# A change to a kernel

A Trainium2 kernel in raw Bass. Each change is traced through the code before it is run; then its result is given, and at the end why.

## The inputs

From the reference program:

~~~python
D_MODEL = 1024
BATCH = 1
SEQ = 256
DEPTH = 2
GRID_W = 64
CTX_LEN = 256
N_MIXERS = 2
N_ATTN_LAYERS = (DEPTH + 1) // 2
N_HGRN_LAYERS = DEPTH // 2
EPS = 1e-6
HEAD_DIM = 64
N_HEADS = D_MODEL // HEAD_DIM
N_KV_HEADS = 4
GROUP = N_HEADS // N_KV_HEADS
WINDOW = 128
BLOCK = 128
ROPE_THETA = 10000.0
ATTN_IN_W = (N_HEADS + 2 * N_KV_HEADS) * HEAD_DIM
HG_EXPAND = 128
HG_HEADS = D_MODEL // HG_EXPAND
HG_DK = HG_EXPAND
HG_DV = D_MODEL // HG_HEADS
HG_DF = HG_HEADS * HG_DK
HG_CHUNK = 32
HG_SPLITS = [HG_DF, 2 * HG_DF, 3 * HG_DF, 3 * HG_DF + D_MODEL]
HG_IN_W = 3 * HG_DF + 2 * D_MODEL
D_FF = 2816
CONV_W = 3
SWA_HEADS = 8
SWA_KV_HEADS = 2
SWA_HEAD_DIM = 64
SWA_WINDOW = 128
SWA_BLOCK = 128
GLA_HEADS = 4
GLA_DK = D_MODEL // 2 // GLA_HEADS
GLA_DV = D_MODEL // GLA_HEADS
GLA_GATE_RANK = 16
GLA_TAU = 16.0
GLA_CHUNK = 64
SWA_Q_W = SWA_HEADS * SWA_HEAD_DIM
SWA_KV_W = SWA_KV_HEADS * SWA_HEAD_DIM
GLA_K_W = GLA_HEADS * GLA_DK
GLA_V_W = GLA_HEADS * GLA_DV
def setup_inputs(seed=0):
    out = dict(first_inputs(seed))
    for name, value in second_inputs(seed + 1).items():
        if name != "x":
            out[name + "_2"] = value
    return out
def setup_inputs(seed=0):
    import zlib
    import numpy as np
    out = dict(_drawn_inputs(seed))
    spreads = {}
    factors = {'norm1_g': 3.311,
     'attn_q_gain': 8.0,
     'attn_k_gain': 8.0,
     'attn_sink': 8.0,
     'hgrn_o_gain': 4.027,
     'hgrn_lb_logits': 4.58,
     'ffn_conv_b': 7.127,
     'ffn1_norm_2': 4.309,
     'mix_norm_2': 3.1,
     'swa_q_norm_2': 8.0,
     'swa_k_norm_2': 8.0,
     'swa_sinks_2': 58.551,
     'gla_gate_bias_2': 3.032,
     'gla_out_norm_2': 6.448,
     'ffn2_norm_2': 5.189}
    for name, (base, spread) in spreads.items():
        noise = np.random.default_rng([zlib.crc32(name.encode()), seed]).standard_normal(out[name].shape)
        drawn = base * np.exp(spread * noise) if base else spread * noise
        out[name] = __import__('jax').numpy.asarray(drawn.astype(out[name].dtype))
    for name, factor in factors.items():
        out[name] = (out[name] * factor).astype(out[name].dtype)
    return out
~~~

## The kernel

This version passes the check below. Parts that the changes do not touch are left out, as marked.

~~~python
import math
from contextlib import ExitStack
import numpy as np
import concourse.bass as bass
from concourse import mybir
F32 = mybir.dt.float32
F32R = mybir.dt.float32r
ALU = mybir.AluOpType
ACT = mybir.ActivationFunctionType
AX_X = mybir.AxisListType.X
P = 128
D = 1024
KD = D // P
T = 256
TT = T // P
# ... lines 16 to 19 left out
HD = 64
NEG = -1.0e30
SCALE = HD ** -0.5
LEVELS = [1, 2, 4, 8, 16, 32, 64]
NL = len(LEVELS) + 1
HG_HEADS = 8
GLA_HEADS = 4
GLA_TAU = 16.0
GLA_RANK = 16
X, C = 0, 1
RAW, RING = 4, 4
SLAB = HALF * P
AHEAD = RING
# ... lines 33 to 138 left out
        qa, ka, va, qb, kb, vb, rb, lr, ga, gb = (w[:, i:j] for i, j in zip(cut[:-1], cut[1:]))
# ... lines 140 to 247 left out
def build(nc, dram, out):
    slabs, panels, start, ada = plan()
    freed, first_tile = tile_plan(start, len(slabs))
    with ExitStack() as ctx:
# ... lines 252 to 254 left out
        def sem(name):
            return ctx.enter_context(nc.semaphore(name))
        raw = [sb(f"raw{n}", [P, 2, SLAB]) for n in range(RAW)]
        w_hi = [sb(f"w_hi{n}", [P, SLAB], F32R) for n in range(RING)]
        w_lo = [sb(f"w_lo{n}", [P, SLAB], F32R) for n in range(RING)]
        res = [sb("res_x", [P, KD, T]), sb("res_c", [P, KD, T])]
        h_hi = sb("h_hi", [P, KD, T], F32R)
        h_lo = sb("h_lo", [P, KD, T], F32R)
        h_fp = sb("h_fp", [P, KD, T])
# ... lines 264 to 269 left out
        lb = sb("lb", [P, 4, KD])
# ... lines 271 to 275 left out
        gate = [sb(f"gate{n}", [P, T]) for n in range(2)]
# ... lines 277 to 281 left out
        def K(name, cols=None):
            at, width = CON[name]
            return con[:, at:at + (cols or width)]
# ... lines 285 to 289 left out
        psum = [ctx.enter_context(nc.psum_tensor(f"bank{n}", [P, 512], F32)) for n in range(8)]
        NORM, ADA, SUMS, TURN = 4, 5, 6, 7
# ... lines 292 to 297 left out
        lo_ready = sem("lo_ready")
        slab_used = sem("slab_used")
        freed_v = sem("freed_v")
        freed_a = sem("freed_a")
# ... lines 302 to 322 left out
        def freed_by(o):
            who, n = freed[o]
            return (freed_v if who == "v" else freed_a), n
        def load(sp, p, i=0, laps=0):
            array, row, count, s, width = panels[p]
            if p >= RAW:
# ... lines 329 to 331 left out
                else:
                    sp.wait_ge(lo_ready, prev[3] + prev[2] + i * 2 * RAW)
# ... lines 334 to 337 left out
        def split_hi(act, k, i=0):
# ... lines 339 to 343 left out
            if k >= RING:
                act.wait_ge(slab_used, k - RING + 1 + i * 8)
            act.activation(w_hi[k % RING][:, 0:width], raw[p % RAW][:, place, 0:width], ACT.Copy)\
                .then_inc(hi_ready, 1)
        def split_lo(dve, k, i=0):
            if k >= len(slabs):
                return
            p, place, width = slabs[k]
            dve.wait_ge(hi_ready, k + 1 + i * 8)
            dve.tensor_tensor(w_lo[k % RING][:, 0:width], raw[p % RAW][:, place, 0:width],
                              w_hi[k % RING][:, 0:width], ALU.subtract).then_inc(lo_ready, 1)
        def three(pe, out_ap, a_hi, a_lo, b_hi, b_lo, start, stop):
            pe.matmul(out_ap, a_hi, b_hi, start=start, stop=False)
            pe.matmul(out_ap, a_hi, b_lo, start=False, stop=False)
            return pe.matmul(out_ap, a_lo, b_hi, start=False, stop=stop)
        def multiply(pe, k, o, hi, lo, blocks=KD, first=True, last=True, k0=0, i=0, lap=4, norm=None):
            pe.wait_ge(lo_ready, k + 1 + i * lap)
            bank = psum[o % 4][:, 0:T]
            for b in range(blocks):
                w = slice(b * P, (b + 1) * P)
                if norm is not None:
                    pe.wait_ge(h_ready, KD * norm + b + 1)
# ... lines 366 to 371 stand in the diff
        def multiply_tokens(pe, k, o, part, groups=4, width=256, norm=None):
            pe.wait_ge(lo_ready, k + 1)
            for t in range(TT):
                for b in range(groups):
                    f = part * groups + b
                    w = slice(b * width, (b + 1) * width)
                    tok = slice(t * P, (t + 1) * P)
                    if norm is not None:
                        pe.wait_ge(h_ready, KD * norm + f + 1)
                    mm = three(pe, psum[(o + t) % 4][:, 0:width], h_hi[:, f, tok], h_lo[:, f, tok],
                               w_hi[k % RING][:, w], w_lo[k % RING][:, w],
                               f == 0, f == KD - 1)
            mm.then_inc(slab_used, 1)
        ADA_PARTS = [(0, ADA_FIRST), (ADA_FIRST, ADA_QKV), (ADA_FIRST + ADA_QKV, ADA_ATT)]
        ADA_BANK = [psum[ADA], psum[ADA], psum[3]]
        def ada_pe(pe, part, first, count):
            at, panels_ = ADA_PARTS[part]
            for n in range(first, first + count):
# ... lines 390 to 392 left out
                for b in range(4):
                    k = 4 * (n % 2) + b
                    mm = pe.matmul(ADA_BANK[part][0:panels_, :], c_wide[:, k, shift_:shift_ + panels_],
                                   raw[p % RAW][:, b // 2, (b % 2) * 512:(b % 2 + 1) * 512],
                                   start=n == 0 and b == 0, stop=n == panels_ - 1 and b == 3)
                mm.then_inc(ada_used, 1)
        def ada_turn_pe(pe, part):
            rows = ADA_PARTS[part][1]
            pe.wait_ge(ada_rows, part + 1)
            for q in range(4):
                mm = pe.transpose(ADA_BANK[part][:, q * rows:(q + 1) * rows],
                                  conv[q // 2][0:rows, (q % 2) * P:(q % 2 + 1) * P], K("ident")[0:rows, 0:rows])
            mm.then_inc(ada_turned, 1)
        def ada_dve(dve, link, part):
# ... lines 407 to 409 left out
            for half in range(2):
                ins = dve.tensor_copy(conv[half][0:rows, :], ADA_BANK[part][0:rows, half * T:(half + 1) * T])
            ins.then_inc(ada_rows, 1)
            dve.wait_ge(ada_turned, part + 1)
            for q in range(4):
# ... lines 415 to 417 left out
                ins = dve.tensor_tensor(into, sums, ada_bias.unsqueeze(2).to_broadcast([P, (end - first) // 4, 2]), ALU.add)
            link(ins)
            for layer in range(2):
                for n, (gains_, chunk) in enumerate(((norm1, 1), (norm2, 4))):
                    if first <= 48 * layer + 8 * chunk < end:
                        for t in (X, C):
                            ins = dve.scalar_tensor_tensor(mod_g[:, layer, n, t, :], mod[:, layer, 8 * chunk:8 * chunk + 8, t],
                                                           1.0, gains_[:, layer, :], ALU.add, ALU.mult)
            ins.then_inc(mod_ready, 1)
            dve.wait_ge(mod_ready, part + 1)
        def norm_act(act, n, t, base_freed, shift, s_before, mod_parts=None):
# ... lines 429 to 432 left out
            for k in range(KD):
                if base_freed is None:
                    act.wait_ge((x_in, ctx_in)[t], 16)
                else:
                    act.wait_ge(*freed_by(base_freed + k))
                act.activation(h_fp[:, k, :], res[t][:, k, :], ACT.Square).then_inc(sq_ready, 1)
            act.wait_ge(norm_sum, n + 1)
            act.activation(rms[:], psum[NORM][:, 0:T], ACT.Sqrt, bias=eps[:], scale=1.0 / D).then_inc(rms_ready, 1)
            if s_before:
                act.wait_ge(slab_used, s_before)
            if mod_parts:
                act.wait_ge(mod_ready, mod_parts)
            for k in range(KD):
                act.wait_ge(h_fp_ready, KD * n + k + 1)
                if shift is None:
                    act.activation(h_hi[:, k, :], h_fp[:, k, :], ACT.Copy).then_inc(h_hi_ready, 1)
                else:
                    act.activation(h_hi[:, k, :], h_fp[:, k, :], ACT.Identity, bias=shift(k)).then_inc(h_hi_ready, 1)
        def norm_pe(pe, n):
            for k in range(KD):
                pe.wait_ge(sq_ready, KD * n + k + 1)
                mm = pe.matmul(psum[NORM][:, 0:T], K("ones"), h_fp[:, k, :], start=k == 0, stop=k == KD - 1)
# ... lines 455 to 486 left out
        def ffn_up_act(act, phase, n_ffn, conv_layer, j, f, i, i8=0):
# ... lines 488 to 495 left out
            else:
                act.wait_ge(freed_v, freed[o - 4][1] + 1 + i8 * 8)
                act.activation(conv[j % 2][:], psum[o % 4][:, 0:T], ACT.Identity, scale=conv_w[:, conv_layer, f, 1:2],
                               bias=conv_b[:, conv_layer, f:f + 1] if isinstance(f, int) else
# ... lines 500 to 506 left out
            act.activation(act_hi[:, f, :], prod[j % 2][:], ACT.Copy).then_inc(act_hi_ready, 1)
        def ffn_up_dve(dve, phase, n_ffn, conv_layer, j, f, i, i8=0):
# ... lines 509 to 511 left out
            if conv_layer is not None:
# ... lines 513 to 516 left out
                dve.scalar_tensor_tensor(cv[:, 1:T], g[:, 0:T - 1], conv_w[:, conv_layer, f, 0:1], cv[:, 1:T],
                                         ALU.mult, ALU.add).then_inc(conv_2, 1)
                dve.wait_ge(conv_2, nc_ + 1 + four)
                dve.scalar_tensor_tensor(cv[:, 0:T - 1], g[:, 1:T], conv_w[:, conv_layer, f, 2:3], cv[:, 0:T - 1],
                                         ALU.mult, ALU.add).then_inc(conv_3, 1)
            split_lo(dve, s + AHEAD, i8)
            dve.wait_ge(slab_used, s + 2 + i8 * 8)
# ... lines 524 to 539 left out
        def residual_dve(dve, phase, t, gain, halves=1):
            s0, o0 = start[phase], first_tile[phase]
            for j in range(KD):
                dve.wait_ge(slab_used, s0 + halves * (j + 1))
                dve.scalar_tensor_tensor(res[t][:, j, :], psum[(o0 + j) % 4][:, 0:T], gain(j), res[t][:, j, :],
                                         ALU.mult, ALU.add).then_inc(freed_v, 1)
                for k in range(halves):
                    split_lo(dve, s0 + halves * j + k + AHEAD)
        def linear_pe(pe, phase, hi, lo, ready=None):
            s0, o0 = start[phase], first_tile[phase]
            for j in range(KD):
                bank_free(pe, o0 + j)
                if ready:
                    ready(j)
                multiply(pe, s0 + j, o0 + j, hi, lo)
# ... lines 555 to 572 left out
        att_v = sb("att_v", [P, 2 * TT, 2 * P])
        att_o = sb("att_o", [P, 2 * TT, D])
        probs = [h_fp[:, 4 + 2 * n:6 + 2 * n, :].rearrange("p a b -> p (a b)") for n in range(2)]
        att_sq = prod
        att_root = gate
        probs_t = [sb(f"probs_t{n}", [P, 4, P]) for n in range(2)]
        close()
        region()
        hg_v = sb("hg_v", [P, TT, D])
        hg_s = res[C][:].rearrange("p h (d v) -> p h d v", d=2)
        hg_sq = sb("hg_sq", [P, T])
# ... lines 584 to 590 stand in the diff
        hg_p = [[sb(f"hg_p{d}{n}", [P, T]) for n in range(2)] for d in range(2)]
        hg_r = [sb(f"hg_r{d}", [P, T]) for d in range(2)]
        hg_u = [sb(f"hg_u{n}", [P, T]) for n in range(2)]
        hg_w = [sb(f"hg_w{n}", [P, T]) for n in range(2)]
        hg_a = [sb(f"hg_a{n}", [P, TT, P]) for n in range(2)]
        hg_kt = h_fp[:, 4:6, :].rearrange("p a (b q) -> p (a b) q", q=P)
        close()
# ... lines 598 to 603 left out
        swa_v = sb("swa_v", [P, TT, P])
        swa_sq = [sb(f"swa_sq{n}", [P, T]) for n in range(2)]
        swa_root = [sb(f"swa_root{n}", [P, T]) for n in range(2)]
        swa_o = sb("swa_o", [P, TT, 4 * P])
        swa_p = [sb(f"swa_p{n}", [P, T]) for n in range(2)]
        swa_pt = [sb(f"swa_pt{n}", [P, TT, P]) for n in range(2)]
# ... lines 610 to 616 left out
        gl_v = sb("gl_v", [P, TT, D])
# ... lines 618 to 638 left out
        p_ready = sem("p_ready")
        esink_ready = sem("esink_ready")
        pt_done = sem("pt_done")
        pt_ready = sem("pt_ready")
        o_done = sem("o_done")
        o_out = sem("o_out")
        ot_done = sem("ot_done")
# ... lines 646 to 651 stand in the diff
        kd_ready = sem("kd_ready")
        kd_ready_b = sem("kd_ready_b")
        kt_done = sem("kt_done")
        kt_ready = sem("kt_ready")
# ... lines 656 to 661 stand in the diff
        lin_sq = sem("lin_sq")
        lin_sum = sem("lin_sum")
        lin_rms = sem("lin_rms")
        lin_norm = sem("lin_norm")
        lin_gated = sem("lin_gated")
        lin_hi = sem("lin_hi")
        lin_ready = sem("lin_ready")
# ... lines 669 to 676 left out
        r_set = sem("r_set")
# ... lines 678 to 683 left out
        def nsink_dve(dve, link):
            link(dve.tensor_scalar(nsink[:, 0:16], V("sink"), -1.0, None, ALU.mult))
            link(dve.tensor_scalar(nsink[:, 16:32], V("swa_sink"), -1.0, None, ALU.mult))
        def qk_pe(pe, phase, tiles, dst, swap, n0, r0, sq, norm, ada_first=None):
            s0, o0 = start[phase], first_tile[phase]
            for m in range(tiles + 2):
                if m < tiles:
                    bank_free(pe, o0 + m)
                    multiply(pe, s0 + m, o0 + m, h_hi, h_lo, norm=norm if m == 0 else None)
# ... lines 693 to 701 left out
                if m >= 2 and swap:
                    pe.wait_ge(*freed_by(o0 + m - 2))
                    if r0 + m - 2:
                        pe.wait_ge(turn_free, r0 + m - 2)
                    pe.matmul(psum[TURN][:, 0:T], K(swap), dst(m - 2), start=True, stop=True).then_inc(qk_turn, 1)
        def qk_act(act, phase, tiles, n0, sq, root):
            s0, o0 = start[phase], first_tile[phase]
            for m in range(tiles + 1):
                n = n0 + m
                if m < tiles:
                    act.wait_ge(slab_used, s0 + m + 1)
# ... lines 713 to 715 left out
                if m >= 1:
                    act.wait_ge(qk_sum, n)
                    if m >= 3:
                        act.wait_ge(*freed_by(o0 + m - 3))
                    act.activation(root[(n - 1) % 2][:], psum[SUMS][:, 0:T], ACT.Sqrt, bias=eps[:],
                                   scale=1.0 / HD).then_inc(qk_rms, 1)
                if m < tiles:
                    split_hi(act, s0 + m + AHEAD)
        def qk_dve(dve, link, phase, tiles, dst, gain, cos, sin, n0, r0, root):
            s0, o0 = start[phase], first_tile[phase]
            for m in range(tiles + 2):
                if 1 <= m <= tiles:
                    n = n0 + m - 1
                    dve.wait_ge(qk_rms, n + 1)
                    if m >= 2:
                        dve.wait_ge(*freed_by(o0 + m - 2))
                    link(dve.reciprocal(rstd[:], root[n % 2][:]))
                    dve.scalar_tensor_tensor(dst(m - 1), psum[(o0 + m - 1) % 4][:, 0:T], gain(m - 1), rstd[:],
                                             ALU.mult, ALU.mult).then_inc(freed_v, 1)
                if m >= 2 and cos:
                    dve.wait_ge(*freed_by(o0 + m - 2))
# ... lines 737 to 743 left out
        def att_pe(pe, units, u0, o_last, probs_, probs_t_, n_in, with_ada=False):
# ... lines 745 to 747 left out
            for m in range(len(units) + 2):
                if m < len(units):
# ... lines 750 to 755 left out
                    mm = pe.matmul(bank[:, 0:keys], q, k, start=True, stop=True, skip_group_check=bool(masks))
# ... lines 757 to 771 left out
                if m >= 2:
# ... lines 773 to 777 left out
                    for b in range(len(v)):
                        mm = pe.matmul(psum[m % 2][:, 0:HD], probs_t_[m % 2][:, b, :], v[b], start=b == 0,
                                       stop=b == len(v) - 1)
                    mm.then_inc(o_done, 1)
        def att_act(act, units, u0, probs_, probs_t_):
            for m in range(len(units) + 1):
                if m < len(units):
# ... lines 785 to 790 left out
                    act.activation(probs_[m % 2][:, 0:keys], psum[4 + m % 2][:, 0:keys], ACT.Exp, bias=ntop4[:, col],
                                   scale=SCALE, accum_out=sums4[:, col]).then_inc(p_ready, 1)
                    act.activation(esink4[:, col], ntop4[:, col], ACT.Exp, bias=units[m][4]).then_inc(esink_ready, 1)
# ... lines 794 to 820 left out
        def turn_pe(pe, o, tiles, u_end, n0):
            pe.wait_ge(o_out, u_end)
            for f in range(tiles):
                if n0 + f >= 2:
                    pe.wait_ge(ot_ready, n0 + f - 1)
                for t in range(TT):
                    mm = pe.transpose(psum[f % 2][:, t * P:(t + 1) * P], o[:, t, f * P:(f + 1) * P], K("ident"))
                mm.then_inc(ot_done, 1)
        def turn_act(act, hi, tiles, n0):
            for f in range(tiles):
                act.wait_ge(ot_done, n0 + f + 1)
                act.activation(hi[:, f, :], psum[f % 2][:, 0:T], ACT.Copy).then_inc(ot_hi, 1)
        def turn_dve(dve, hi, lo, tiles, n0):
            for f in range(tiles):
                dve.wait_ge(ot_hi, n0 + f + 1)
                dve.tensor_tensor(lo[:, f, :], psum[f % 2][:, 0:T], hi[:, f, :], ALU.subtract).then_inc(ot_ready, 1)
        STEPS = [1, 2, 4, 8, 16, 32, 64, 128]
        NSTEP = len(STEPS)
        done = {"b": 0, "f": 0}
        def decay_step(eng, way, p, r, m, heads=False):
            signal = decay_f if way == "f" else decay_b
            shape = "p h (b c m) -> p (h b) c m" if heads else "p (b c m) -> p b c m"
            pv, rv = (x.rearrange(shape, c=2, m=m) for x in (p, r))
            near, far, end = (0, 1, m - 1) if way == "f" else (1, 0, 0)
            blocks = pv.shape[1]
            for x, side, other in ((rv, near, far), (pv, far, near)):
                eng.tensor_tensor(x[:, :, side, :], x[:, :, side, :],
                                  pv[:, :, other, end:end + 1].to_broadcast([P, blocks, m]), ALU.mult)\
                    .then_inc(signal, 1)
                done[way] += 1
                eng.wait_ge(signal, done[way])
        def decay_f_step(dve, p, r, m, heads=False):
            decay_step(dve, "f", p, r, m, heads)
        def decay_b_step(pool, p, r, m):
            decay_step(pool, "b", p, r, m)
        def values_pe(pe, phase, first_slab, groups, o, norm=None):
            s0 = start[phase] + first_slab
            for g in range(groups):
                bank_free(pe, o + 2 * g)
                bank_free(pe, o + 2 * g + 1)
                for part in range(2):
                    multiply_tokens(pe, s0 + 2 * g + part, o + 2 * g, part, norm=norm if g == 0 else None)
        def values_act(act, phase, first_slab, groups, o, dst):
            s0 = start[phase] + first_slab
            for g in range(groups):
                act.wait_ge(slab_used, s0 + 2 * g + 2)
                for t in range(TT):
                    act.activation(dst[:, t, g * 256:(g + 1) * 256], psum[(o + 2 * g + t) % 4][:, 0:256], ACT.Copy)\
# ... lines 869 to 937 stand in the diff
            for k in range(8):
# ... lines 939 to 967 stand in the diff
            q = hg_q[n % 2]
# ... lines 969 to 974 stand in the diff
                    other = 1 - c if l == 8 else c
                    u = (q if l == 0 else hg_u[l % 2])[:, other * P:(other + 1) * P]
                    mm = pe.matmul(psum[4 + a % 2][:, c * P:(c + 1) * P], hg_w[l % 2][:, c * P:(c + 1) * P], u,
                                   start=True, stop=True)
                mm.then_inc(a_done, 1)
            if 1 <= l:
                a = LV * h + l - 1
                pe.wait_ge(a_ready, a + 1)
                if l == 1 and h:
                    pe.wait_ge(lin_norm, h)
                for c in range(TT):
                    to = 1 - c if l - 1 == 8 else c
                    mm = pe.matmul(psum[SUMS][:, to * P:(to + 1) * P], hg_v[:, c, h * P:(h + 1) * P],
                                   hg_a[a % 2][:, c, :], start=l == 1 and c == 0, stop=False, skip_group_check=True)
# ... lines 989 to 994 stand in the diff
                mm.then_inc(pv_done, 1)
        def hgx_sum_pe(pe, h):
            pe.wait_ge(lin_sq, h + 1)
            if h:
                pe.wait_ge(lin_rms, h)
            pe.matmul(psum[TURN][:, 0:T], K("ones"), hg_sq[:], start=True, stop=True).then_inc(lin_sum, 1)
        def hgx_pe(pe):
            phase = "hg_x"
# ... lines 1003 to 1028 stand in the diff
                    dve.wait_ge(pv_done, 10 * h)
                link(dve.memset(rf[:], 1.0))
                dve.tensor_tensor(hg_w[0][:], kf[:], kb[:], ALU.add).then_inc(uw_ready, 1)
# ... lines 1032 to 1055 stand in the diff
                if a >= 2:
                    dve.wait_ge(pv_done, 10 * ((a - 2) // LV) + (a - 2) % LV + 1)
                at = psum[4 + a % 2][:, 0:T].rearrange("p (c t) -> p c t", t=P)
                if l - 1 == 8:
                    ins = dve.tensor_copy(hg_a[a % 2][:], at)
                else:
                    mask = K("both")[:, (l - 1) * P:l * P].unsqueeze(1).to_broadcast([P, TT, P])
                    ins = dve.tensor_tensor(hg_a[a % 2][:], at, mask, ALU.mult)
                ins.then_inc(a_ready, 1)
        def hgx_out_dve(dve, link, h):
# ... lines 1066 to 1068 left out
            dve.scalar_tensor_tensor(conv[0][:], psum[SUMS][:, 0:T], V("o_gain"), rstd[:], ALU.mult, ALU.mult)\
                .then_inc(lin_norm, 1)
            dve.wait_ge(lin_norm, h + 1)
            dve.tensor_tensor(prod[0][:], conv[0][:], hg_g[n % 2][:], ALU.mult).then_inc(lin_gated, 1)
            dve.wait_ge(lin_hi, h + 1)
            dve.tensor_tensor(hg_o_lo[:, h, :], prod[0][:], hg_o_hi[:, h, :], ALU.subtract).then_inc(lin_ready, 1)
        def hgx_dve(dve, link):
# ... lines 1076 to 1096 stand in the diff
            s0, o0 = start[phase], first_tile[phase]
            act.wait_ge(state_done, HG_HEADS)
            values_act(act, phase, 0, 4, o0, hg_v)
            for h in range(HG_HEADS + 1):
                n = HG_HEADS + h
                if h < HG_HEADS:
                    for part in range(4):
                        k = 8 + 4 * h + part
                        if part < 2:
                            hg_forget_act(act, s0 + k, o0 + k, n, part)
                        else:
                            act.wait_ge(slab_used, s0 + k + 1)
                            if h >= 2:
                                act.wait_ge(pv_done, 10 * (h - 1))
                                act.wait_ge(lin_gated, h - 1)
                            dst = hg_q if part == 2 else hg_g
                            act.activation(dst[n % 2][:], psum[(o0 + k) % 4][:, 0:T], ACT.Silu).then_inc(freed_a, 1)
                        if h >= 2 and part == 0:
                            hgx_out_act(act, h - 2)
                        split_hi(act, s0 + k + AHEAD)
                if h == HG_HEADS:
                    hgx_out_act(act, h - 2)
                    hgx_out_act(act, h - 1)
        def hgx_out_act(act, h):
            act.wait_ge(pv_done, 10 * h + 10)
            act.activation(hg_sq[:], psum[SUMS][:, 0:T], ACT.Square).then_inc(lin_sq, 1)
            act.wait_ge(lin_sum, h + 1)
            act.activation(hg_root[:], psum[TURN][:, 0:T], ACT.Sqrt, bias=eps[:], scale=1.0 / P).then_inc(lin_rms, 1)
            act.wait_ge(lin_gated, h + 1)
            act.activation(hg_o_hi[:, h, :], prod[0][:], ACT.Copy).then_inc(lin_hi, 1)
# ... lines 1127 to 1142 stand in the diff
        def gla_pe(pe, n):
            phase = f"b{n}_gla"
            s0, o0 = start[phase], first_tile[phase]
            for m in range(9):
                bank_free(pe, o0 + m)
                multiply(pe, s0 + m, o0 + m, h_hi, h_lo)
                if m == 1:
                    pe.wait_ge(*freed_by(o0))
                    for h in range(GLA_HEADS):
                        w = V("gla_gate")[0:GLA_RANK, (GLA_HEADS * n + h) * P:(GLA_HEADS * n + h + 1) * P]
                        mm = pe.matmul(psum[4 + h // 2][:, (h % 2) * T:(h % 2 + 1) * T], w, gl_lr[0:GLA_RANK, :],
                                       start=True, stop=True)
                    mm.then_inc(z_done, 1)
            values_pe(pe, phase, 9, 4, o0 + 9)
            for o in range(o0 + 13, o0 + 17):
                pe.wait_ge(*freed_by(o))
            for j in range(UG + 1):
                if j < UG:
# ... lines 1161 to 1163 left out
                    if l:
                        pe.wait_ge(uw_ready, 10 * HG_HEADS + DG * n + j - 1)
                        pe.wait_ge(w_ready, DG * n + j - 1)
                    else:
                        pe.wait_ge(*freed_by(o0 + 8))
                        pe.wait_ge(z_min, GLA_HEADS * (n + 1))
                    if j >= 2:
                        pe.wait_ge(a_ready, LV * HG_HEADS + a - 1)
                    for h in range(GLA_HEADS):
# ... lines 1173 to 1176 left out
                        mm = pe.matmul(psum[4 + j % 2][:, h * P:(h + 1) * P], w, u, start=True, stop=True)
                    mm.then_inc(a_done, 1)
                if j >= 1:
# ... lines 1180 to 1182 left out
                    pe.wait_ge(a_ready, LV * HG_HEADS + a + 1)
                    for f in range(2 * GLA_HEADS):
                        mm = pe.matmul(psum[f // 2][:, (f % 2) * T + to * P:(f % 2) * T + (to + 1) * P],
                                       gl_v[:, c, f * P:(f + 1) * P], gl_a[(j - 1) % 2][:, f // 2, :],
                                       start=j == 1 and f % 2 == 0, stop=j == UG, skip_group_check=True)
                    mm.then_inc(pv_done, 1)
            for h in range(GLA_HEADS):
# ... lines 1190 to 1192 left out
                for d in range(2):
                    mm = pe.matmul(psum[SUMS][:, 0:T], K("ones"), gl_sq[h % 2][:, d * T:(d + 1) * T], start=d == 0,
                                   stop=d == 1)
                mm.then_inc(lin_sum, 1)
            pe.wait_ge(lin_norm, HG_HEADS + 2 * GLA_HEADS * (n + 1))
        def gla_act(act, n):
            phase = f"b{n}_gla"
            s0, o0 = start[phase], first_tile[phase]
            for m in range(9):
                split_hi(act, s0 + m + AHEAD)
                if m == 2:
                    act.wait_ge(z_done, n + 1)
                    for h in range(GLA_HEADS):
                        act.activation(gl_r[:, h, :], psum[4 + h // 2][:, (h % 2) * T:(h % 2 + 1) * T], ACT.Abs,
                                       bias=V("gla_bias")[:, GLA_HEADS * n + h:GLA_HEADS * n + h + 1]).then_inc(z_abs, 1)
                    act.wait_ge(z_abs, GLA_HEADS * (n + 1))
                    act.activation(gl_r[:], gl_r[:], ACT.Exp, scale=-1.0).then_inc(z_exp, 1)
                    act.wait_ge(z_exp, 2 * n + 1)
                    act.activation(gl_r[:], gl_r[:], ACT.Ln, bias=1.0).then_inc(z_ln, 1)
                    act.wait_ge(z_sub, n + 1)
                    act.activation(gl_p[:], gl_p[:], ACT.Exp, scale=1.0 / GLA_TAU).then_inc(z_exp, 1)
            values_act(act, phase, 9, 4, o0 + 9, gl_v)
            for h in range(GLA_HEADS):
                v = HG_HEADS + GLA_HEADS * n + h
                act.wait_ge(pv_done, 10 * HG_HEADS + UG * (n + 1))
# ... lines 1218 to 1230 left out
        def gla_dve(dve, link, n):
            phase = f"b{n}_gla"
            s0, o0 = start[phase], first_tile[phase]
            for m in range(9):
                dve.wait_ge(slab_used, s0 + m + 1)
                bank = psum[(o0 + m) % 4][:, 0:T]
                if m == 0:
                    ins = dve.tensor_copy(gl_lr[:], bank)
# ... lines 1239 to 1436 left out
        def _(pe):
# ... lines 1438 to 1469 left out
            for n in range(2):
# ... lines 1471 to 1476 left out
                bank_free(pe, o)
                bank_free(pe, o + 1)
# ... lines 1479 to 1483 left out
                linear_pe(pe, f"b{n}_r", h_hi, h_lo)
# ... lines 1485 to 1490 left out
        def _(act):
# ... lines 1492 to 1495 left out
            act.activation(lb[:, 0:2, :], lb[:, 0:2, :], ACT.Exp).then_inc(lb_exp, 1)
            for k in range(AHEAD):
                split_hi(act, k)
            for t in (X, C):
# ... lines 1500 to 1502 left out
                for k in (10, 11):
                    split_hi(act, start[phase] + k + AHEAD)
            for t in (X, C):
                att_act(act, ATT[t], N_ATT * t, probs, probs_t)
                turn_act(act, h_hi, KD, KD * t)
                for k in range(KD):
                    split_hi(act, start["attn_out_" + "xc"[t]] + k + AHEAD)
            for t in (X, C):
                phase = "ffn0_" + "xc"[t]
                norm_act(act, 2 + t, t, first_tile["attn_out_" + "xc"[t]], shift(0, 1, t), start[phase])
                ffn_up(act, ffn_up_act, phase, t, 0)
# ... lines 1514 to 1520 stand in the diff
                split_hi(act, start["hg_out"] + k + AHEAD)
            norm_act(act, 6, X, first_tile["hg_out"], shift(1, 1, X), start["ffn1"])
            ffn_up(act, ffn_up_act, "ffn1", 2, 1)
            ffn_down_act(act, "ffn1")
            before = "ffn1_down"
            for n in range(2):
# ... lines 1527 to 1531 left out
                split_hi(act, start[f"b{n}_swa"] + 5 + AHEAD)
# ... lines 1533 to 1537 left out
                for k in range(KD):
                    split_hi(act, start[f"b{n}_out"] + k + AHEAD)
# ... lines 1540 to 1544 left out
        def _(dve):
            steps = [0]
            def link(ins):
                steps[0] += 1
                ins.then_inc(v_step, 1)
                dve.wait_ge(v_step, steps[0])
# ... lines 1551 to 1554 left out
            both = V("lb", "p (l k) -> p l k", dict(l=2))
            link(dve.tensor_tensor(lb[:, 2, :], both[:, 0, :], both[:, 1, :], ALU.max))
            for n in range(2):
                ins = dve.tensor_tensor(lb[:, n, :], both[:, n, :], lb[:, 2, :], ALU.subtract)
            ins.then_inc(lb_top, 1)
# ... lines 1560 to 1571 left out
            for t in (X, C):
# ... lines 1573 to 1577 left out
                dve.wait_ge(slab_used, start[phase] + 12)
                for j in range(TT):
                    ins = dve.tensor_copy(att_v[:, TT * t + j, :], psum[(first_tile[phase] + 10 + j) % 4][:, 0:T])
                    ins.then_inc(freed_v, 1)
# ... lines 1582 to 1647 left out
~~~

## The check

Each version is built for the chip and then run in the instruction-level simulator with its race detector on. The run must end, and the outputs must be finite and agree with the reference within bounds. A version can fail by a data race, a semaphore race, a deadlock, NaN or inf, wrong values, a read of memory that it has not written, or a refusal by the build. The simulator fills memory that was never written with NaN and refuses most reads of bytes that still belong to an earlier tile. The race detector takes semaphore waits and drains, with what follows from them, as order. Queue order serves between TensorE's matmuls and transposes, except in the row-tile case below; on another engine it does not order a compute instruction's write after an earlier compute instruction's read, whatever the distance. It also counts as data races, when nothing orders them, two engines on one PSUM bank and 32-partition quadrant, reads included; two matmuls from different row tiles of one tiling mode into one bank and quadrant; and two Pool instructions in which different Q7 cores both read or both write the same 16 partitions, the cores being counted from each operand's start partition. A wait on an engine's compute instruction covers its earlier compute instructions. Most reads of SBUF or PSUM bytes last written under another tensor's name are refused, padding included.

## Change 1, to the kernel above

~~~diff
--- before.py
+++ after.py
@@ -366,6 +366,15 @@
                 mm = three(pe, bank, w_hi[k % RING][:, w], w_lo[k % RING][:, w], hi[:, k0 + b, :], lo[:, k0 + b, :],
                            first and b == 0, last and b == blocks - 1)
             mm.then_inc(slab_used, 1)
+        def multiply_half(pe, k, o, hi, lo, half):
+            if half == 0:
+                pe.wait_ge(lo_ready, k + 1)
+            for b in range(half * KD // 2, (half + 1) * KD // 2):
+                w = slice(b * P, (b + 1) * P)
+                mm = three(pe, psum[o % 4][:, 0:T], w_hi[k % RING][:, w], w_lo[k % RING][:, w], hi[:, b, :], lo[:, b, :],
+                           b == 0, b == KD - 1)
+            if half:
+                mm.then_inc(slab_used, 1)
         def bank_free(pe, o):
             if o >= 4:
                 pe.wait_ge(*freed_by(o - 4))
@@ -584,7 +593,6 @@
         hg_root = sb("hg_root", [P, T])
         hg_o_hi = sb("hg_o_hi", [P, KD, T], F32R)
         hg_o_lo = sb("hg_o_lo", [P, KD, T], F32R)
-        hg_sig = [[h_fp[:, 2 * d + n, :] for n in range(2)] for d in range(2)]
         hg_q = [sb(f"hg_q{n}", [P, T]) for n in range(2)]
         hg_g = [sb(f"hg_g{n}", [P, T]) for n in range(2)]
         hg_k = [[sb(f"hg_k{d}{n}", [P, T]) for n in range(2)] for d in range(2)]
@@ -646,6 +654,7 @@
         ot_hi = sem("ot_hi")
         ot_ready = sem("ot_ready")
         sig_ready = sem("sig_ready")
+        p_set = sem("p_set")
         f_ready = sem("f_ready")
         decay_b = sem("decay_b")
         decay_f = sem("decay_f")
@@ -656,6 +665,7 @@
         state_done = sem("state_done")
         state_ready = sem("state_ready")
         uw_ready = sem("uw_ready")
+        uw_ready_b = sem("uw_ready_b")
         a_done = sem("a_done")
         a_ready = sem("a_ready")
         pv_done = sem("pv_done")
@@ -869,69 +879,72 @@
                         .then_inc(freed_a, 1)
                 for part in range(2):
                     split_hi(act, s0 + 2 * g + part + AHEAD)
+        def hg_decays(d, n):
+            return gate[d] if n < HG_HEADS and n % 2 else hg_r[d]
         def hg_forget_act(act, s, o, n, d):
+            h, u = n % HG_HEADS, 2 * n + d
             act.wait_ge(slab_used, s + 1)
-            if n >= 2:
-                act.wait_ge(f_ready, n - 1)
-            act.activation(hg_sig[d][n % 2], psum[o % 4][:, 0:T], ACT.Sigmoid).then_inc(freed_a, 1)
+            if 2 <= n < HG_HEADS + 2:
+                act.wait_ge((kd_ready, kd_ready_b)[d], n - 1)
+            elif n >= 2:
+                act.wait_ge(pv_done, 10 * (h - 1))
+            p = hg_p[d][n % 2]
+            act.activation(p[:], psum[o % 4][:, 0:T], ACT.Sigmoid).then_inc(freed_a, 1)
+            act.wait_ge(*freed_by(o))
+            act.activation(p[:], p[:], ACT.Identity, scale=lb[:, 3, h:h + 1], bias=lb[:, 2, h:h + 1]).then_inc(p_set, 1)
+            act.wait_ge(p_set, u + 1)
+            act.activation(hg_k[d][n % 2][:], p[:], ACT.Identity, scale=-1.0, bias=1.0).then_inc(f_ready, 1)
         def hgc_pe(pe):
             phase = "hg_c"
             s0, o0 = start[phase], first_tile[phase]
             values_pe(pe, phase, 0, 4, o0, norm=4)
             for h in range(HG_HEADS + 1):
-                if h < HG_HEADS:
-                    for d in range(2):
+                g = h - 1
+                for d in range(2):
+                    if h < HG_HEADS:
                         k = 8 + 2 * h + d
                         bank_free(pe, o0 + k)
                         multiply(pe, s0 + k, o0 + k, h_hi, h_lo)
-                if h >= 1:
-                    g = h - 1
-                    pe.wait_ge(kd_ready, g + 1)
-                    pe.wait_ge(kd_ready_b, g + 1)
-                    if g:
-                        pe.wait_ge(kt_ready, g)
-                    for d in range(2):
-                        for t in range(TT):
-                            mm = pe.transpose(psum[TURN][:, (2 * d + t) * P:(2 * d + t + 1) * P],
-                                              hg_r[d][:, t * P:(t + 1) * P], K("ident"))
-                    mm.then_inc(kt_done, 1)
-                    pe.wait_ge(kt_ready, g + 1)
-                    if g:
-                        pe.wait_ge(state_ready, g)
-                    for d in range(2):
-                        for t in range(TT):
-                            mm = pe.matmul(psum[SUMS][:, d * P:(d + 1) * P], hg_kt[:, 2 * d + t, :],
-                                           hg_v[:, t, g * P:(g + 1) * P], start=t == 0, stop=t == TT - 1)
-                    mm.then_inc(state_done, 1)
+                    if h >= 1 and d == 0:
+                        pe.wait_ge(kd_ready, g + 1)
+                        pe.wait_ge(kd_ready_b, g + 1)
+                        if g:
+                            pe.wait_ge(kt_ready, g)
+                        for way in range(2):
+                            for t in range(TT):
+                                mm = pe.transpose(psum[TURN][:, (2 * way + t) * P:(2 * way + t + 1) * P],
+                                                  hg_decays(way, g)[:, t * P:(t + 1) * P], K("ident"))
+                        mm.then_inc(kt_done, 1)
+                    if h >= 1 and d == 1:
+                        pe.wait_ge(kt_ready, g + 1)
+                        if g:
+                            pe.wait_ge(state_ready, g)
+                        for way in range(2):
+                            for t in range(TT):
+                                mm = pe.matmul(psum[SUMS][:, way * P:(way + 1) * P], hg_kt[:, 2 * way + t, :],
+                                               hg_v[:, t, g * P:(g + 1) * P], start=t == 0, stop=t == TT - 1)
+                        mm.then_inc(state_done, 1)
         def hgc_act(act):
             phase = "hg_c"
             s0, o0 = start[phase], first_tile[phase]
             values_act(act, phase, 0, 4, o0, hg_v)
             for h in range(HG_HEADS + 1):
-                if h < HG_HEADS:
-                    for d in range(2):
+                g = h - 1
+                for d in range(2):
+                    if h < HG_HEADS:
                         k = 8 + 2 * h + d
                         hg_forget_act(act, s0 + k, o0 + k, h, d)
                         split_hi(act, s0 + k + AHEAD)
-                if h >= 1:
-                    g = h - 1
-                    act.wait_ge(kt_done, g + 1)
-                    if g:
-                        act.wait_ge(state_done, g)
-                    act.activation(hg_kt, psum[TURN][:].rearrange("p (b q) -> p b q", q=P), ACT.Copy)\
-                        .then_inc(kt_ready, 1)
-                    act.wait_ge(state_done, g + 1)
-                    act.activation(hg_s[:, g, :, :], psum[SUMS][:, 0:2 * P].rearrange("p (d v) -> p d v", v=P), ACT.Copy)\
-                        .then_inc(state_ready, 1)
-        def hg_start_head(dve, link, h, n, o_f, o_b):
-            if 2 <= n < HG_HEADS + 2:
-                dve.wait_ge(kd_ready_b, min(n - 1, HG_HEADS))
-            for d, o in ((0, o_f), (1, o_b)):
-                dve.wait_ge(*freed_by(o))
-                link(dve.tensor_scalar(hg_p[d][n % 2][:], hg_sig[d][n % 2], lb[:, 3, h:h + 1], lb[:, 2, h:h + 1],
-                                       ALU.mult, ALU.add))
-                ins = dve.tensor_scalar(hg_k[d][n % 2][:], hg_p[d][n % 2][:], -1.0, 1.0, ALU.mult, ALU.add)
-            ins.then_inc(f_ready, 1)
+                    if h >= 1 and d == 0:
+                        act.wait_ge(kt_done, g + 1)
+                        if g:
+                            act.wait_ge(state_done, g)
+                        act.activation(hg_kt, psum[TURN][:].rearrange("p (b q) -> p b q", q=P), ACT.Copy)\
+                            .then_inc(kt_ready, 1)
+                    if h >= 1 and d == 1:
+                        act.wait_ge(state_done, g + 1)
+                        act.activation(hg_s[:, g, :, :], psum[SUMS][:, 0:2 * P].rearrange("p (d v) -> p d v", v=P),
+                                       ACT.Copy).then_inc(state_ready, 1)
         def hgc_dve(dve, link):
             phase = "hg_c"
             s0, o0 = start[phase], first_tile[phase]
@@ -939,29 +952,30 @@
                 split_lo(dve, s0 + k + AHEAD)
             for h in range(HG_HEADS):
                 k = 8 + 2 * h
-                hg_start_head(dve, link, h, h, o0 + k, o0 + k + 1)
-                dve.wait_ge(f_ready, h + 1)
-                if h:
-                    dve.wait_ge(kt_done, h)
-                link(dve.memset(hg_r[0][:], 1.0))
+                p, decays = hg_p[0][h % 2][:], hg_decays(0, h)[:]
+                if h >= 2:
+                    dve.wait_ge(kt_done, h - 1)
+                link(dve.memset(decays, 1.0))
+                dve.wait_ge(f_ready, 2 * h + 1)
                 for m in STEPS[:4]:
-                    decay_f_step(dve, hg_p[0][h % 2][:], hg_r[0][:], m)
+                    decay_f_step(dve, p, decays, m)
                 split_lo(dve, s0 + k + AHEAD)
                 for m in STEPS[4:]:
-                    decay_f_step(dve, hg_p[0][h % 2][:], hg_r[0][:], m)
-                dve.tensor_tensor(hg_r[0][:], hg_r[0][:], hg_k[0][h % 2][:], ALU.mult).then_inc(kd_ready, 1)
+                    decay_f_step(dve, p, decays, m)
+                dve.tensor_tensor(decays, decays, hg_k[0][h % 2][:], ALU.mult).then_inc(kd_ready, 1)
                 split_lo(dve, s0 + k + 1 + AHEAD)
         def hgc_pool(pool):
             for h in range(HG_HEADS):
-                pool.wait_ge(f_ready, h + 1)
-                if h:
-                    pool.wait_ge(kt_done, h)
-                pool.memset(hg_r[1][:], 1.0).then_inc(r_set, 1)
+                decays = hg_decays(1, h)[:]
+                if h >= 2:
+                    pool.wait_ge(kt_done, h - 1)
+                pool.memset(decays, 1.0).then_inc(r_set, 1)
                 pool.wait_ge(r_set, h + 1)
+                pool.wait_ge(f_ready, 2 * h + 2)
                 for m in STEPS:
-                    decay_b_step(pool, hg_p[1][h % 2][:], hg_r[1][:], m)
-                pool.tensor_tensor(hg_r[1][:], hg_r[1][:], hg_k[1][h % 2][:], ALU.mult).then_inc(kd_ready_b, 1)
-        PARTS = [(0, 1), (2, 3), (4, 5, 6), (7, 8, 9)]
+                    decay_b_step(pool, hg_p[1][h % 2][:], decays, m)
+                pool.tensor_tensor(decays, decays, hg_k[1][h % 2][:], ALU.mult).then_inc(kd_ready_b, 1)
+        HALVES = [(0,), (1,), (2,), (3, 4), (5,), (6,), (7, 8), (9,)]
         LV = 9
         def hgx_unit_pe(pe, h, l):
             n = HG_HEADS + h
@@ -969,6 +983,8 @@
             if l < LV:
                 a = LV * h + l
                 pe.wait_ge(uw_ready, 10 * h + l + 1)
+                if l:
+                    pe.wait_ge(uw_ready_b, LV * h + l)
                 if l >= 2 or h:
                     pe.wait_ge(a_ready, a - 1)
                 for c in range(TT):
@@ -989,6 +1005,7 @@
                 mm.then_inc(pv_done, 1)
             if l == LV:
                 pe.wait_ge(uw_ready, 10 * h + 10)
+                pe.wait_ge(uw_ready_b, LV * h + LV)
                 for d in range(2):
                     mm = pe.matmul(psum[SUMS][:, 0:T], hg_s[:, h, d, :], hg_u[d][:], start=False, stop=d == 1,
                                    skip_group_check=True)
@@ -1003,26 +1020,30 @@
             s0, o0 = start[phase], first_tile[phase]
             values_pe(pe, phase, 0, 4, o0, norm=5)
             for h in range(HG_HEADS + 1):
-                for part in range(4):
+                for step in range(8):
                     if h < HG_HEADS:
-                        k = 8 + 4 * h + part
-                        bank_free(pe, o0 + k)
-                        multiply(pe, s0 + k, o0 + k, h_hi, h_lo)
-                    if h >= 2 and part == 0:
+                        k = 8 + 4 * h + step // 2
+                        if step % 2 == 0:
+                            bank_free(pe, o0 + k)
+                        multiply_half(pe, s0 + k, o0 + k, h_hi, h_lo, step % 2)
+                    if h >= 2 and step == 0:
                         hgx_sum_pe(pe, h - 2)
                     if h >= 1:
-                        if h == 1 and part == 0:
+                        if h == 1 and step == 0:
                             pe.wait_ge(*freed_by(o0 + 7))
                             pe.wait_ge(state_ready, HG_HEADS)
-                        for l in PARTS[part]:
+                        for l in HALVES[step]:
                             hgx_unit_pe(pe, h - 1, l)
             hgx_sum_pe(pe, HG_HEADS - 1)
+        def half(x, l, side):
+            return x[:].rearrange("p (b c m) -> p b c m", c=2, m=STEPS[l - 1])[:, :, side, :]
         def hgx_unit_dve(dve, link, h, l):
             n = HG_HEADS + h
             q, kf, kb = hg_q[n % 2], hg_k[0][n % 2], hg_k[1][n % 2]
-            pf, pb, rf, rb = hg_p[0][n % 2], hg_p[1][n % 2], hg_r[0], hg_r[1]
+            pf, rf = hg_p[0][n % 2], hg_r[0]
             if l == 0:
                 dve.wait_ge(*freed_by(first_tile["hg_x"] + 8 + 4 * h + 3))
+                dve.wait_ge(f_ready, 2 * n + 2)
                 if h == 0:
                     dve.wait_ge(kt_done, HG_HEADS)
                 if h:
@@ -1032,24 +1053,15 @@
             else:
                 if l >= 2:
                     decay_f_step(dve, pf[:], rf[:], STEPS[l - 2])
-                    dve.wait_ge(decay_b, 2 * (NSTEP * (HG_HEADS + h) + l - 1))
-                if l == 1:
-                    dve.wait_ge(r_set, HG_HEADS + h + 1)
                 if l >= 2:
                     dve.wait_ge(a_done, LV * h + l - 1)
                 if l == LV:
                     dve.wait_ge(a_done, LV * h + LV)
-                    dve.tensor_tensor(hg_u[0][:], q[:], pf[:], ALU.mult)
-                    dve.tensor_tensor(hg_u[1][:], q[:], pb[:], ALU.mult).then_inc(uw_ready, 1)
+                    dve.tensor_tensor(hg_u[0][:], q[:], pf[:], ALU.mult).then_inc(uw_ready, 1)
                 else:
-                    m = STEPS[l - 1]
-                    def half(x, c):
-                        return x[:].rearrange("p (b c m) -> p b c m", c=2, m=m)[:, :, c, :]
                     u, w = hg_u[l % 2], hg_w[l % 2]
-                    dve.tensor_tensor(half(u, 1), half(q, 1), half(pf, 1), ALU.mult)
-                    dve.tensor_tensor(half(u, 0), half(q, 0), half(pb, 0), ALU.mult)
-                    dve.tensor_tensor(half(w, 0), half(kf, 0), half(rf, 0), ALU.mult)
-                    dve.tensor_tensor(half(w, 1), half(kb, 1), half(rb, 1), ALU.mult).then_inc(uw_ready, 1)
+                    dve.tensor_tensor(half(u, l, 1), half(q, l, 1), half(pf, l, 1), ALU.mult)
+                    dve.tensor_tensor(half(w, l, 0), half(kf, l, 0), half(rf, l, 0), ALU.mult).then_inc(uw_ready, 1)
             if l >= 1:
                 a = LV * h + l - 1
                 dve.wait_ge(a_done, a + 1)
@@ -1076,21 +1088,17 @@
             phase = "hg_x"
             s0, o0 = start[phase], first_tile[phase]
             dve.wait_ge(con_in, 32)
-            for k in range(8):
+            for k in range(7):
                 split_lo(dve, s0 + k + AHEAD)
             for h in range(HG_HEADS + 1):
-                n = HG_HEADS + h
-                for part in range(4):
+                for step in range(8):
                     if h >= 1:
-                        if part == 0 and h >= 2:
+                        if step == 0 and h >= 2:
                             hgx_out_dve(dve, link, h - 2)
-                        for l in PARTS[part]:
+                        for l in HALVES[step]:
                             hgx_unit_dve(dve, link, h - 1, l)
-                    if h < HG_HEADS:
-                        k = 8 + 4 * h + part
-                        split_lo(dve, s0 + k + AHEAD)
-                        if part == 3:
-                            hg_start_head(dve, link, h, n, o0 + k - 3, o0 + k - 2)
+                    if step % 2 == 0 and 4 * h + step // 2 <= 4 * HG_HEADS:
+                        split_lo(dve, s0 + 7 + 4 * h + step // 2 + AHEAD)
             hgx_out_dve(dve, link, HG_HEADS - 1)
         def hgx_act(act):
             phase = "hg_x"
@@ -1127,16 +1135,27 @@
         def hgx_pool(pool):
             for h in range(HG_HEADS):
                 n = HG_HEADS + h
-                pool.wait_ge(f_ready, n + 1)
+                q, kb, pb, rb = hg_q[n % 2], hg_k[1][n % 2], hg_p[1][n % 2], hg_r[1]
                 if h == 0:
                     pool.wait_ge(kt_done, HG_HEADS)
                 else:
                     pool.wait_ge(pv_done, 10 * h)
-                pool.memset(hg_r[1][:], 1.0).then_inc(r_set, 1)
+                pool.memset(rb[:], 1.0).then_inc(r_set, 1)
                 pool.wait_ge(r_set, n + 1)
-                for l in range(2, 10):
-                    pool.wait_ge(uw_ready, 10 * h + l)
-                    decay_b_step(pool, hg_p[1][n % 2][:], hg_r[1][:], STEPS[l - 2])
+                pool.wait_ge(f_ready, 2 * n + 2)
+                pool.wait_ge(*freed_by(first_tile["hg_x"] + 8 + 4 * h + 3))
+                for l in range(1, LV + 1):
+                    if l >= 2:
+                        decay_b_step(pool, pb[:], rb[:], STEPS[l - 2])
+                        pool.wait_ge(a_done, LV * h + l - 1)
+                    if l == LV:
+                        pool.wait_ge(a_done, LV * h + LV)
+                        pool.tensor_tensor(hg_u[1][:], q[:], pb[:], ALU.mult).then_inc(uw_ready_b, 1)
+                    else:
+                        u, w = hg_u[l % 2], hg_w[l % 2]
+                        pool.tensor_tensor(half(u, l, 0), half(q, l, 0), half(pb, l, 0), ALU.mult)
+                        pool.tensor_tensor(half(w, l, 1), half(kb, l, 1), half(rb, l, 1), ALU.mult)\
+                            .then_inc(uw_ready_b, 1)
         UG = 17
         DG = 15
         UNITS_G = [(l, c) for l in range(8) for c in range(TT)] + [(8, 0)]
@@ -1514,7 +1533,6 @@
                 ffn_down_act(act, phase)
             norm_act(act, 4, C, first_tile["ffn0_c_down"], shift(1, 0, C), start["hg_c"])
             hgc_act(act)
-            act.wait_ge(f_ready, HG_HEADS)
             norm_act(act, 5, X, first_tile["ffn0_x_down"], shift(1, 0, X), start["hg_x"])
             hgx_act(act)
             for k in range(KD):
~~~

### Trace

1. Hunks in order.
   - `multiply_half` is new: eight blocks split 4+4, bank `o % 4`, `lo_ready` waited in half 0, `slab_used` raised in half 1.
   - `hg_sig` (views of `h_fp[0:4]`) goes. `p_set` and `uw_ready_b` are new.
   - `hg_decays` alternates `hg_r[d]` and `gate[d]` in hg_c.
   - `hg_forget_act` now makes p and k on ScalarE, and `f_ready` counts two per head.
   - `hgc_pe` and `hgc_act` interleave transposes and states with d.
   - `hg_start_head` goes. `hgc_dve` and `hgc_pool` memset first and wait `f_ready` afterwards.
   - `HALVES` replaces `PARTS`, and the PE unit waits `uw_ready_b`.
   - The DVE unit keeps only forward halves. The split_lo schedule shifts.
   - `hgx_pool` writes the backward halves of `hg_u`/`hg_w`.
   - `act.wait_ge(f_ready, HG_HEADS)` goes.

2. `multiply_half`: half 0 runs b=0..3 with start at b=0, half 1 runs b=4..7 with stop at b=7. Between halves, PE writes banks 4, 5, SUMS and TURN. The open group sits in banks 0..3, so no `first_mm` touches its bank, and the Trainium skill's PSUM page limits the bit clear to the output's bank. `slab_used` rises once per slab after the last use of both weight slots. The values hold.

3. `hg_forget_act`, d=0, n=0: u=0, sigmoid into `hg_p[0][0]`, wait on its own `freed_by(o)`, affine in place, `p_set` 1, then k = 1-p and `f_ready` 1. d=1 gives 2, so head n ends at 2n+2. The waits `2 * h + 1` and `2 * h + 2` match. At n=2 `kd_ready`/`kd_ready_b` reach 1, after head 0's last read of p and k. n=9 waits 8. n=10 (h=2) waits `pv_done` 10, which needs `uw_ready` 10 and `uw_ready_b` 9, so both engines have finished head 0's p and k. `bias=1.0` as an immediate is legal on ScalarE and already serves the Ln.

4. Was the removed `f_ready` wait before norm 5 needed? It guarded vector reads of `hg_sig` in `h_fp`, which no longer exist. `hg_kt` in `h_fp[4:6]` is read by PE until `state_done` 8, and `hgc_act` waits `state_done, g + 1` with g=7. That removal is sound.

5. hg_decays reuse: h=0 takes `hg_r`, h=1 `gate`, h=2 `hg_r` after `kt_done` 1, h=7 `gate` after `kt_done` 6. PE transposes the same name by `hg_decays(way, g)`. hg_x starts on `hg_r` after `kt_done` 8. On Pool, `gate[1]` at h=1 follows `f_ready` 2, raised by ScalarE after ffn0. Reuse within the phase is ordered.

6. What orders Pool's first memset, at h=0? The old lines were `pool.wait_ge(f_ready, h + 1)` and then the memset of `hg_r[1]`. Now `if h >= 2` skips the only wait, so `pool.memset(decays, 1.0)` runs behind nothing that hgc_pool prints. `hg_r[1]` is allocated after `close()` and `region()`, which suggests space shared with `att_v`, `att_o`, `probs_t` and their neighbours. DVE's own memset comes after its ffn0 work, but Pool has no such history in the printed lines. The Pool block that calls hgc_pool is left out, and so are the region sizes. If the block has no earlier wait, this write is unordered against attention's accesses, and attention would later overwrite the ones. This is a strong suspicion, not a certainty.

7. hg_x split_lo counts: first 0..6, then 7+j for j=0..32, ending at 39, which is 40 slabs. Slab 11 is split at j=0, before the DVE unit in h=1 waits for tile 11. PE at h=1 step 7 needs slab 15, split at j=4 in h=1 step 0. ScalarE at h=2 waits `pv_done` 10, which PE raises at h=1 step 7. No cycle appears.

8. `HALVES`: (0),(1),(2),(3,4),(5),(6),(7,8),(9) covers 0..9 once. `uw_ready_b` gets nine per head, for l=1..9. PE waits 9h+l for l=1..8 and 9h+9 at l=9. Counts agree. DVE's removed `decay_b` and `r_set` waits guarded its reads of `pb` and `rb`, and those reads are gone too.

9. Buffers against PE in hgx_pool: l=1 writes `hg_u[1]` and `hg_w[1]` after `pv_done` 10h, or fresh at h=0. l=2 waits `a_done` 9h+1, l=8 waits 9h+7, so unit l-2 has finished with the slot. l=9 waits 9h+9. DVE writes the opposite halves, disjoint bytes. Pool's q is covered by `freed_by(...+3)`, and Silu of q comes before that tile.

10. Pool against itself: are its in-place decay writes ordered after its own reads? Take h=0. At l=1, m=1, the last instruction reads `half(rb, 1, 1)` and raises `uw_ready_b` to 1. Nothing waits for that on Pool. At l=2, `decay_b_step(pool, pb[:], rb[:], STEPS[0])` comes first. With way b, near=1, its first instruction writes `rv[:, :, 1, :]` with m=1: exactly the elements just read. The wait `a_done` 1 stands after the decay step, and it would only cover unit 0 anyway. The waits inside `decay_step` are for its own two instructions.

11. Does the second decay write fare better? It writes `pb` side 0, which the l=1 u-multiply read. It follows a wait on the first decay instruction, which by the stated rule covers earlier ones, so it is ordered. The first write to `rb` is not. The check says queue order off TensorE does not order a write after an earlier read. The middle trip l=5 repeats the pattern with m=8 on both sides, and l=8 reads with m=128 what l=9 writes.

12. Was this guarded before? The removed `pool.wait_ge(uw_ready, 10 * h + l)` held Pool's step until DVE had read `rb`. The reader moved to Pool and the wait went with no substitute on `uw_ready_b`. DVE has a similar write of `rf` after its own read, with only waits on older units between, in code that passed. That tempers certainty about the detector, but does not supply an order for Pool.

13. Weighing: counts, PSUM groups and the slab schedule hold. Two accesses lack order: Pool's h=0 memset of `hg_r[1]`, which would be met first if the unseen Pool block has no wait, and Pool's `rb` write after its own read in every hg_x unit from l=2, visible in the printed lines. The forecast is a data race. The doubt lies in the DVE precedent and the left-out Pool prologue.

Verdict before the run: it fails with a data race (chance of passing: 23 in 100).

### Result

The version failed with a data race.

~~~text
RaceCondition: Single-core race (core 0)
WRITE(att_o) without proper synchronization with prior op WRITE(hg_r1) which is Pool instruction #5, but this WRITE is only synchronized with Pool instructions through #4.
Prior Instruction I-844 :  PL Memset out=[dt.float32@hg_r1_set:[[256, 128], [1, 256]]] mode=Const constant=1065353216  update:S[r_set]++1
Current Instruction I-19758 : DVE TensorScalarPtr wait:S[o_done]>=58 out=[dt.float32@att_o_set+3840:[[4096, 128], [1, 64]]] in=[dt.float32@bank1_set:[[512, 128], [1, 64]], dt.float32@rden4_set+1:[[4, 128], [1, 1]]] op0=AluOpType.mult reverse0=False op1=AluOpType.bypass reverse1=False apply_transpose=False is_tensor_scalar_addr=False is_scalar_tensor_tensor=False is_tensor_tensor_scan=False negate_second_output=False  update:S[o_out]++1
Prior Instruction Traceback:
  File 
~~~

## Trying a fix

Step 6: `hg_r1` is Pool #5, the h=0 memset, racing DVE's `att_o` write. A wait on `f_ready` 2 restores order. Also mended: step 12's lost Pool wait, and a hidden deadlock: ScalarE awaits `slab_used` from half 1, while `hgx_sum_pe` holds PE before it on `lin_sq`.

~~~diff
--- before.py
+++ after.py
@@ -968,4 +968,6 @@
             for h in range(HG_HEADS):
                 decays = hg_decays(1, h)[:]
+                if h == 0:
+                    pool.wait_ge(f_ready, 2)
                 if h >= 2:
                     pool.wait_ge(kt_done, h - 1)
@@ -1111,4 +1113,6 @@
                     for part in range(4):
                         k = 8 + 4 * h + part
+                        if h >= 2 and part == 0:
+                            hgx_out_act(act, h - 2)
                         if part < 2:
                             hg_forget_act(act, s0 + k, o0 + k, n, part)
@@ -1120,6 +1124,4 @@
                             dst = hg_q if part == 2 else hg_g
                             act.activation(dst[n % 2][:], psum[(o0 + k) % 4][:, 0:T], ACT.Silu).then_inc(freed_a, 1)
-                        if h >= 2 and part == 0:
-                            hgx_out_act(act, h - 2)
                         split_hi(act, s0 + k + AHEAD)
                 if h == HG_HEADS:
@@ -1147,4 +1149,5 @@
                 for l in range(1, LV + 1):
                     if l >= 2:
+                        pool.wait_ge(uw_ready_b, LV * h + l - 1)
                         decay_b_step(pool, pb[:], rb[:], STEPS[l - 2])
                         pool.wait_ge(a_done, LV * h + l - 1)
~~~

ScalarE raises `f_ready` 2 behind `slab_used` counts from hg_c, hence after attention, and needs nothing from Pool. With `hgx_out_act` ahead of `hg_forget_act`, `lin_sq` needs only `pv_done` 10(h-1), raised in the previous head's step 7; PE can then reach half 1. Pool's new wait counts its own finished unit. The main remaining risk is an ordering that rests on left-out lines. Chance of passing: 84 in 100.

The patched version passed the check.

The run confirms that the patched version passes; it was not run on a chip. The patch cures the fault: Pool's h=0 memset now waits for ScalarE's first head, while the split multiplies and Pool's backward halves stay. No run tested the `hgx_out_act` move alone, though the printed waits show that it is needed. The `uw_ready_b` wait is not proven needed: DVE's like `rf` write has no such wait and passes.

## Why change 1 failed

The check takes semaphore waits and drains as order, so two engines' writes to the same bytes need such a path. Before the change, `pool.wait_ge(f_ready, h + 1)` stood ahead of the memset, and DVE raised that count in `hg_start_head`, after its attention work.

The second rule: a wait must not need a count that is raised only behind it. Before, a whole `multiply` raised `slab_used` ahead of `hgx_sum_pe`.

A chip could be harmed too. Per the Trainium skill's page "Trainium Architecture — The Big Picture", engines run in parallel and synchronize only through semaphores. Pool's ones could be overwritten by attention output, and the decay steps would then not multiply from ones (not run).

The trace in hindsight. The forecast was right. Step 6 decided it, though it rested on the unprinted Pool block and region sizes; the message settles both.

Step 7 is false: "No cycle appears". In hgx at h=2, PE's `hgx_sum_pe(0)` in step 0 waits `lin_sq` 1. ScalarE raises that in `hgx_out_act(0)`, placed after part 0's `hg_forget_act`, which waits for the `slab_used` count of k=16; PE raises that only in step 1. That is a deadlock behind the race (not run); the patched version moves `hgx_out_act` ahead. Step 13 misses it when it says that the "slab schedule" holds.

Steps 10 to 13 count Pool's `rb` write after its own read as a second race. No run reported it, and the patched version puts a wait there, so the pass does not decide it. DVE's like write of `rf`, named in step 12, passes without one.

To carry over. When a wait is moved behind a memset, check the first trip: a memset of memory reused from an earlier phase must come after a wait or an explicit drain, its own or an earlier one on its engine, that covers that phase's accesses to the bytes. When a multiply is split around another wait, recheck who raises that wait's count and what that engine waits for first.
